# A change to a kernel

A Trainium2 kernel in Tile. Each change is traced through the code before it is run; then its result is given, and at the end why.

## The inputs

From the reference program:

~~~python
D_MODEL = 1024
BATCH = 1
SEQ = 512
DEPTH = 1
GRID_W = 64
HEAD_DIM = 64
NA_HEADS = 8
NA_KH_MAX = 8
NA_KW = 16
NA_QBLK = 16
NA_BAND = 2 * NA_KW
NA_W = NA_HEADS * HEAD_DIM
GQA_HEADS = 8
GQA_KV_HEADS = 2
GQA_QBLK = 128
ROPE_THETA = 10000.0
GQA_Q_W = GQA_HEADS * HEAD_DIM
GQA_KV_W = GQA_KV_HEADS * HEAD_DIM
MEM_TOKENS = 256
MEM_HEADS = 4
MEM_HEAD_DIM = 128
MEM_W = MEM_HEADS * MEM_HEAD_DIM
N_BRANCH = 3
BRANCH_WIDTH = 512
GATE_W = N_BRANCH * D_MODEL
IN_W = 3 * NA_W + GQA_Q_W + 2 * GQA_KV_W + MEM_W + GATE_W
N_EXPERTS = 16
EC_CAPACITY_FACTOR = 2
D_FF_EXPERT = 1024
LN_EPS = 1e-5
RMS_EPS = 1e-6
DN_ALPHA = (2 * DEPTH) ** 0.25
DN_BETA = (8 * DEPTH) ** -0.25
NEG_INF = -1e30
kernel_name = "hybrid_natten_gqa_mem_ec_moe_deepnorm"
_drawn_inputs = setup_inputs
def setup_inputs(seed: int = 0) -> dict:
    key = jax.random.key(seed)
    ks = jax.random.split(key, 20)
    def nrm(k, shape, scale):
        return jax.random.normal(k, shape, jnp.float32) * scale
    return {
        "x": nrm(ks[0], (BATCH, SEQ, D_MODEL), 1.0),
        "mem": nrm(ks[1], (BATCH, MEM_TOKENS, D_MODEL), 1.0),
        "w_in": nrm(ks[2], (DEPTH, D_MODEL, IN_W), D_MODEL ** -0.5),
        "b_gate": nrm(ks[3], (DEPTH, GATE_W), 0.1),
        "na_rpb": nrm(ks[4], (DEPTH, NA_HEADS, 2 * NA_KH_MAX - 1, 2 * NA_KW - 1), 0.05),
        "gqa_q_gain": 1.0 + nrm(ks[5], (DEPTH, HEAD_DIM), 0.1),
        "gqa_k_gain": 1.0 + nrm(ks[6], (DEPTH, HEAD_DIM), 0.1),
        "w_mem_kv": nrm(ks[7], (DEPTH, D_MODEL, 2 * MEM_W), D_MODEL ** -0.5),
        "w_branch": nrm(ks[8], (DEPTH, N_BRANCH, BRANCH_WIDTH, D_MODEL), BRANCH_WIDTH ** -0.5),
        "w_out": nrm(ks[9], (DEPTH, D_MODEL, D_MODEL), D_MODEL ** -0.5 * DN_BETA),
        "ln1_g": 1.0 + nrm(ks[10], (DEPTH, D_MODEL), 0.1),
        "ln1_b": nrm(ks[11], (DEPTH, D_MODEL), 0.02),
        "w_router": nrm(ks[12], (DEPTH, D_MODEL, N_EXPERTS), D_MODEL ** -0.5),
        "w_gate_up": nrm(ks[13], (DEPTH, N_EXPERTS, D_MODEL, 2 * D_FF_EXPERT), D_MODEL ** -0.5),
        "w_down": nrm(ks[14], (DEPTH, N_EXPERTS, D_FF_EXPERT, D_MODEL), D_FF_EXPERT ** -0.5 * DN_BETA),
        "ln2_g": 1.0 + nrm(ks[15], (DEPTH, D_MODEL), 0.1),
        "ln2_b": nrm(ks[16], (DEPTH, D_MODEL), 0.02),
    }
def setup_inputs(seed=0):
    import zlib
    import numpy as np
    out = dict(_drawn_inputs(seed))
    spreads = {}
    factors = {'b_gate': 8.0,
     'na_rpb': 26.693,
     'gqa_q_gain': 8.0,
     'gqa_k_gain': 8.0,
     'ln1_b': 2.799,
     'ln2_b': 2.869}
    for name, (base, spread) in spreads.items():
        noise = np.random.default_rng([zlib.crc32(name.encode()), seed]).standard_normal(out[name].shape)
        drawn = base * np.exp(spread * noise) if base else spread * noise
        out[name] = __import__('jax').numpy.asarray(drawn.astype(out[name].dtype))
    for name, factor in factors.items():
        out[name] = (out[name] * factor).astype(out[name].dtype)
    return out
~~~

## The kernel

This version passes the check below. Parts that the changes do not touch are left out, as marked.

~~~python
import math
from contextlib import ExitStack
import concourse.bass as bass
import concourse.tile as tile
from concourse import mybir
from concourse.masks import make_identity
from concourse._compat import with_exitstack
F32 = mybir.dt.float32
F32R = mybir.dt.float32r
F16 = mybir.dt.float16
I32 = mybir.dt.int32
AF = mybir.ActivationFunctionType
# ... lines 13 to 15 left out
P = 128
D = 1024
S = 512
KD = 8
NT = 4
# ... lines 21 to 37 left out
def _blocks():
# ... lines 39 to 46 left out
    blocks, i, r = [], 0, 0
# ... lines 48 to 64 left out
def layer_kernel(ctx: ExitStack, tc: tile.TileContext, xt, xn, first0, wu, bgate, rpb, gains, wrt,
# ... lines 66 to 68 left out
    def dump(name, ap):
        if name in dbg:
            nc.sync.dma_start(dbg[name], ap)
    cp = ctx.enter_context(tc.tile_pool(name="cp", bufs=1))
    rp = ctx.enter_context(tc.tile_pool(name="rp", bufs=1))
    sp = ctx.enter_context(tc.tile_pool(name="sp", bufs=4))
    ps = ctx.enter_context(tc.tile_pool(name="ps", bufs=1, space=PSUM))
    ctx.enter_context(tc.manual_schedule())
    def R(tag, shape, name, dt=F32, bufs=None):
        return rp.tile(shape, dt, name=name, tag=tag, bufs=bufs)
    PS_BUFS = {"mm": 3, "S": 2, "T": 2, "Y": 1}
    def PB(tag, name, shape=(P, 512)):
        return ps.tile(list(shape), F32, name=name, tag=tag, bufs=PS_BUFS[tag])
    def small(shape, name, dt=F32, bufs=2):
        return sp.tile(shape, dt, name=name, tag=name, bufs=bufs)
    def hi_lo(hi, lo, src, ref=None):
        nc.scalar.copy(hi, src)
        hi = hi if ref is None else ref
        nc.vector.tensor_tensor(lo, src, hi.bitcast(F32), op=ALU.subtract)
# ... lines 88 to 94 left out
    def rsqrt_col(var, scale):
        v, hv, y, a = (small([P, 1], n) for n in ("rq_v", "rq_h", "rq_y", "rq_a"))
        nc.gpsimd.tensor_scalar(v, var, scale, LN_EPS, op0=ALU.mult, op1=ALU.add)
# ... lines 98 to 104 left out
    att = []
    def twin(tag):
        if tag not in twins:
            if tag == "raw":
                t = R("raw", [P, 2, 1024], "raw_twin")
            else:
                if not att:
                    att.append(R("Q7", [P, 4, 1024], "att_twin"))
                t = att[0][:, 0:2] if tag == "P" else att[0][:, 2:4]
            twins[tag] = [t, 0]
        t = twins[tag]
        t[1] += 1
        return t[0][:, (t[1] - 1) % 2]
    def both_pt(pattern, **kw):
# ... lines 119 to 134 stand in the diff
        def __init__(self):
            self.nd = 0
            self.ns = 0
            self.used = 0
            self.raw = {}
            self.hl = {}
        def _dma(self):
            i = self.nd
            if 2 <= i < 10:
                if i in (2, 6):
                    self.wide = R("Q4" if i == 2 else "Q5", [P, 4, 1024], f"raw{i}")
                t = self.wide[:, (i - 2) % 4]
            else:
                t = twin("raw")
# ... lines 149 to 151 left out
            for f in after.pop(i, ()):
                f()
        def _split(self):
# ... lines 155 to 157 left out
            raw = self.raw.pop(i)
# ... lines 159 to 163 left out
            hi_lo(hi, lo, raw)
            self.hl[i] = (hi, lo)
            self.ns += 1
        def prefetch(self, n=2):
            while self.ns < min(N_UNITS, self.used + n):
                self._split()
            while self.nd < min(N_UNITS, self.ns + self.AHEAD_DMA):
                self._dma()
        def take(self, n=1):
            while self.ns < self.used + n:
                self._split()
            r = [self.hl.pop(self.used + j) for j in range(n)]
            self.used += n
            return r
    after = {}
    ws = Stream()
    fr = R("Q2", [P, 4096], "first")
    fh = R("M", [P, 4096], "firsth", F32R)
    fl = R("Q6", [P, 4096], "firstl", F32R)
# ... lines 183 to 189 left out
    class Mem:
        def __init__(self, t):
            self.t = t
# ... lines 193 to 196 left out
    xh = R("G0", [P, KD, S], "xh", F32R)
    xl = R("G1", [P, KD, S], "xl", F32R)
# ... lines 199 to 203 left out
    ws.nd = 2
# ... lines 205 to 209 left out
    ws.hl[0] = ws.hl[1] = None
    ws.ns = 2
    def split_x(c):
        hi_lo(xh[:, 2 * c:2 * c + 2], xl[:, 2 * c:2 * c + 2], xr[:, 2 * c:2 * c + 2])
    ident = cp.tile([P, P], F32, name="ident")
# ... lines 215 to 255 left out
    def t_unit(acc, u, rh, rl, low_last=False):
# ... lines 257 to 266 left out
    def n_chunk(acc, us, ah, al, m, hooks={}):
        c = slice(m * P, (m + 1) * P)
        for k in range(KD):
            hooks.get(k, lambda: None)()
            h = us[k // 4][0].rearrange("p (k c) -> p k c", k=4)[:, k % 4]
            lo = us[k // 4][1].rearrange("p (k c) -> p k c", k=4)[:, k % 4]
# ... lines 273 to 275 left out
    def wide_part(acc, u, kp, ah, al, m):
        c = slice(m * P, (m + 1) * P)
        h, lo = (x.rearrange("p (k c) -> p k c", k=2) for x in u)
        for k in range(2):
            kk = 2 * kp + k
            nc.tensor.matmul(acc, ah[:, kk, c], h[:, k], start=(kk == 0), stop=False)
            nc.tensor.matmul(acc, ah[:, kk, c], lo[:, k], start=False, stop=False)
            nc.tensor.matmul(acc, al[:, kk, c], h[:, k], start=False, stop=(kk == KD - 1))
    def first_rows(accs):
        for k in range(2):
            for m in range(2):
                nc.tensor.matmul(accs[m], mem_at(fr, k)[:, m * P:m * P + P], first_w(fr, k), start=(k == 0), stop=False)
        for k in range(2, 4):
            for a, b in ((fh, fh), (fl, fh), (fh, fl)):
                for m in range(2):
                    nc.tensor.matmul(accs[m], mem_at(a, k)[:, m * P:m * P + P], first_w(b, k), start=False, stop=False)
    def late_rows(accs, u, kp):
        h, lo = (x.rearrange("p (k c) -> p k c", k=2) for x in u)
        for a, b in ((memh, h), (meml, h), (memh, lo)):
            for k in range(2):
                for m in range(2):
                    nc.tensor.matmul(accs[m], a[:, 2 * kp + k, m * P:m * P + P], b[:, k], start=False,
                                     stop=(kp == 3 and k == 1 and b is lo))
    ST = {}
    def g_mem():
        zz = R("Q3", [P, 4, 1024], "mkvzs")
        ST["A5"] = zz[:, 0:2]
# ... lines 303 to 310 stand in the diff
            acc = PB("mm", f"mk{h}")
            t_unit(acc[:, :256], u, memh, meml)
            split_x(h)
            yield
            nc.vector.tensor_copy(mk[:, h], acc[:, :256])
        def q_item(h):
            u, = ws.take()
            ws.prefetch()
            acc = PB("mm", f"qm{h}")
            t_unit(acc, u, xh, xl)
            yield
            nc.scalar.activation(qm[:, h], acc, AF.Copy, scale=1.0 / math.sqrt(128.0))
        def v_items():
            accs = [PB("mm", f"mv{m}") for m in range(2)]
            ws.take(2)
            for a, b in ((1536, 2304), (2304, 3072), (3072, 4096)):
                first_split(a, b)
            first_rows(accs)
            yield
            for kp in range(2, 4):
                ws.prefetch(1)
                if kp == 3:
                    hi_lo(*(t[:, :1536].rearrange("p (k c) -> p k c", k=2)[:, :, :256] for t in (fh, fl, fr)))
                    ws.prefetch(2)
                u, = ws.take()
                late_rows(accs, u, kp)
                yield
            for m in range(2):
                nc.scalar.copy(mv[:, m], accs[m])
        yield from v_items()
        for h in range(4):
            yield from k_item(h)
        for h in range(4):
            yield from q_item(h)
    bg = []
    def then(*fs):
        return lambda: [f() for f in fs]
    def rope_stages(q, zs, nh, which):
        nt, m0 = (NT, 0) if which else (2, 2 * q - 2)
        n = nt * nh
        z = zs.rearrange("p m (h f) -> p (m h) f", f=64)
# ... lines 352 to 358 stand in the diff
            nc.scalar.activation(sq, z, AF.Square)
        def s2():
            nc.vector.tensor_reduce(ss, sq, axis=AX.X, op=ALU.add)
            nc.vector.tensor_scalar(ss, ss, 1.0 / 64.0, RMS_EPS, op0=ALU.mult, op1=ALU.add)
            rsqrt(rs, ss, small([P, n], f"sh{n}", bufs=1), small([P, n], f"sa{n}", bufs=1))
        def s3():
            nc.vector.tensor_tensor(z, z, rs[:, :, None].to_broadcast([P, n, 64]), op=ALU.mult)
            nc.vector.tensor_tensor(z, z, gain_t[:, which, None, :].to_broadcast([P, n, 64]), op=ALU.mult)
        def s4():
            z2 = zs.rearrange("p m (h i two) -> p m h i two", i=32, two=2)
            u2 = sqf[:, :n * 64].rearrange("p (m h i two) -> p m h i two", m=nt, i=32, two=2)
            t2 = t.rearrange("p (m h i two) -> p m h i two", m=nt, i=32, two=2)
            d2 = zr.rearrange("p (m h i two) -> p m h i two", m=nt, i=32, two=2)
# ... lines 372 to 376 left out
            for i, op in enumerate((ALU.subtract, ALU.add)):
                nc.gpsimd.tensor_tensor(d2[:, :, :, :, i], t2[:, :, :, :, i], u2[:, :, :, :, i], op=op)
        def heads_T(pairs, each=True):
            tp = PB("mm", f"rT{q}{pairs[0]}", (P, len(pairs), nt, P))
            zc = zr.rearrange("p (m c) -> p m c", m=nt)
            for i, pair in enumerate(pairs):
                for m in range(nt):
                    nc.tensor.transpose(tp[:, i, m], zc[:, m, pair * P:(pair + 1) * P], ident)
            return [tp[:, i].rearrange("p m c -> p (m c)") for i in range(len(pairs))] if each else tp
        tk = []
        def sk(g):
            if g == 0:
                tk.extend(heads_T((0,)))
            src = tk[0][g * 64:g * 64 + 64]
            for o in (0, 64):
                nc.scalar.copy(khh[o:o + 64, g], src)
            for o in (0, 64):
                nc.vector.tensor_tensor(klo[o:o + 64, g], src, khh[o:o + 64, g].bitcast(F32), op=ALU.subtract)
        def sq_(g):
# ... lines 396 to 398 left out
            d = [ST["qs"][g].rearrange("p (i h) t -> p h i t", h=2)[:, h, :, m0 * P:(m0 + 2) * P] for h in range(2)]
            for h in range(2):
                nc.scalar.copy(d[h][hb:hb + 64], src[h])
            for h in range(2):
                nc.vector.tensor_tensor(d[h][lb:lb + 64], src[h], d[h][hb:hb + 64].bitcast(F32), op=ALU.subtract)
        khh, klo = ST["khh"], ST["klo"]
        if which:
            return [s1, s2, s3, s4, lambda: sk(0), lambda: sk(1)]
        return [s1, s2, s3, s4, lambda: sq_(0), lambda: sq_(1)]
    def g_gqa():
        kk = R("Q6", [P, 4, S], "kk", F32R)
# ... lines 410 to 421 stand in the diff
            ws.prefetch(2 if m == NT - 1 else 1)
# ... lines 423 to 433 stand in the diff
                    us += ws.take()
                    ws.prefetch(2 if kp < 2 else 3 - kp)
                for i in range(2):
                    wide_part(accs[i], us[kp], kp, xh, xl, 2 * q - 2 + i)
                if q == 2 and kp % 2:
                    ws.prefetch(1 + kp // 2)
                yield
            for i in range(2):
                nc.scalar.copy(zs[:, i], accs[i])
            rope.append(rope_stages(q, zs, 8, 0))
            if q == 1:
# ... lines 445 to 465 stand in the diff
        nc.sync.dma_start(vs[64:128], v[0:64, 1:4])
    def gate_piece(g, j, dst):
        u, = ws.take()
        ws.prefetch()
        acc = PB("mm", f"gate{g}{j}")
        t_unit(acc, u, xh, xl)
        return lambda: nc.scalar.activation(dst, acc, AF.Tanh, bias=bg_t[:, g * 8 + j:g * 8 + j + 1], scale=0.5)
    def proj_piece(u, jj, yh, yl, nm):
        acc = PB("mm", nm)
        h = u[0].rearrange("p (k c) -> p k c", k=4)[:, :, jj * P:(jj + 1) * P]
        lo = u[1].rearrange("p (k c) -> p k c", k=4)[:, :, jj * P:(jj + 1) * P]
        t_piece(acc, lambda k: h[:, k], lambda k: lo[:, k], yh, yl, 4)
        return acc
    def g_branch(g, first, pre=None):
        if first:
            ST["macc"] = R("M", [P, KD, S], "macc")
        macc = ST["macc"]
        for jp in range(4):
            th = []
            for jj in range(2):
                t = R("t", [P, S], f"th{g}{jp}{jj}", bufs=2)
                th.append(t)
                ev = gate_piece(g, 2 * jp + jj, t)
                yield
                ev()
            u, = ws.take()
            ws.prefetch()
            for jj in range(2):
                j = 2 * jp + jj
                acc = proj_piece(u, jj, *ST[f"y{g}"], f"pr{g}{j}")
                yield
                if first:
                    nc.vector.scalar_tensor_tensor(macc[:, j], th[jj], 1.0, acc, op0=ALU.add, op1=ALU.mult)
                else:
                    tmp = R("tmp", [P, S], f"tm{g}{j}", bufs=2)
                    nc.vector.scalar_tensor_tensor(tmp, th[jj], 1.0, acc, op0=ALU.add, op1=ALU.mult)
                    nc.gpsimd.tensor_tensor(macc[:, j], macc[:, j], tmp, op=ALU.add)
            if pre:
                yield from pre(jp)
    def g_na_qk(hp):
        if hp == 0:
            nq = R("Q1", [P, 6, S], "nqk", F32R)
            ST["nqk"], ST["nklo"] = nq[:, 0:4], nq[:, 4:6]
        st, klo = ST["nqk"], ST["nklo"]
        for i in range(2):
            u, = ws.take()
            ws.prefetch()
# ... lines 513 to 515 left out
            for h in range(2):
# ... lines 517 to 524 left out
                else:
# ... lines 526 to 528 left out
                    for o in (hb, lb):
                        nc.vector.tensor_tensor(klo[o:o + 64, h], src, k[o:o + 64].bitcast(F32), op=ALU.subtract)
    def g_na_gates():
        sg = R("Q4", [P, KD, S], "sg")
        ST["sg"] = sg
        for j in range(8):
            ev = gate_piece(0, j, sg[:, j])
            yield
            ev()
    def recip_norm(pt, sm, heads):
        rc = small([P, 2], "rc")
        nc.vector.reciprocal(rc, sm)
        for h in range(2):
            nc.vector.tensor_scalar(heads(h), heads(h), rc[:, h:h + 1], None, op0=ALU.mult)
    class MemUnit:
        def __init__(self, hp, m):
            self.hp, self.m = hp, m
        def S(self):
            self.s = PB("S", f"ms{self.hp}{self.m}", (P, 2, 256))
            for h in range(2):
                nc.tensor.matmul(self.s[:, h], ST["qmT"][:, 2 * self.hp + h, self.m * P:(self.m + 1) * P],
                                 ST["mkT"][:, 2 * self.hp + h], start=True, stop=True)
        def soft(self):
            self.p = twin("P")[:, :512].rearrange("p (h c) -> p h c", h=2)
            nm = small([P, 2], "nm")
            self.sm = small([P, 2], "sm")
            nc.vector.tensor_reduce(nm, self.s, axis=AX.X, op=ALU.max, negate=True)
            for h in range(2):
                nc.scalar.activation(self.p[:, h], self.s[:, h], AF.Exp, bias=nm[:, h:h + 1],
                                     accum_out=self.sm[:, h:h + 1])
        def norm(self):
            recip_norm(self.p, self.sm, lambda h: self.p[:, h])
        def T(self):
            self.t = PB("T", f"mt{self.hp}{self.m}", (P, 4, P))
            for i in range(4):
                nc.tensor.transpose(self.t[:, i], self.p[:, i // 2, (i % 2) * P:(i % 2 + 1) * P], ident)
        def tev(self):
            self.pt = twin("PT")[:, :512].rearrange("p (k c) -> p k c", k=4)
            nc.vector.tensor_copy(self.pt, self.t)
        def PV(self):
            self.y = PB("Y", f"my{self.hp}{self.m}", (P, 2, P))
            for h in range(2):
                hh = 2 * self.hp + h
                for kc in range(2):
                    nc.tensor.matmul(self.y[:, h], ST["mv"][:, kc, hh * P:(hh + 1) * P], self.pt[:, 2 * h + kc],
                                     start=(kc == 0), stop=(kc == 1))
        def yev(self):
# ... lines 576 to 581 stand in the diff
        def S(self):
            self.s = []
            for h in range(2):
                g = self.hp // 2
                tok = slice(self.m * P, (self.m + 1) * P)
                q = ST["qs"][g][:, 2 * (self.hp % 2) + h, tok]
                s = PB("S", f"gs{self.hp}{self.m}{h}")
                nc.tensor.matmul(s, q, ST["khh"][:, g], start=True, stop=False)
                nc.tensor.matmul(s, q, ST["klo"][:, g], start=False, stop=True)
                self.s.append(s)
        def soft(self):
            self.p = twin("P").rearrange("p (h c) -> p h c", h=2)
            self.sm = small([P, 2], "sm")
            nm = small([P, 2], "nm")
            for h in range(2):
                nc.vector.tensor_reduce(nm[:, h:h + 1], self.s[h], axis=AX.X, op=ALU.max, negate=True)
# ... lines 598 to 627 stand in the diff
            for c in range(8):
                p0 = bq * 64 + c
                nc.sync.dma_start(bf[p0:p0 + 57:8], bass.AP(
                    tensor=rpb.tensor, offset=rpb.offset + 2 * hp * 8 * 63 + 15 - 8 * bq - c,
                    ap=[[64 * 63, 8], [63, 16], [1, 48]]))
        if hp % 2 == 0:
            bm = R("Q4", [P, 2, 3, 256], f"bm{hp}")
        else:
            bm = ST["b01"][:, 2:4].rearrange("p a n -> p (a n)")[:, :1536].rearrange("p (h t n) -> p h t n", h=2, t=3)
        for ty in range(3):
            for h in range(2):
# ... lines 639 to 643 left out
        ST[f"bm{hp}"] = bm
    class NaUnit:
        BLK = (0, 1, 3, 4)
        def __init__(self, hp, cp2):
            self.hp, self.cp2 = hp, cp2
            self.id = f"{hp}{cp2}"
        def S(self):
            self.s = [PB("S", f"ns{self.id}{h}", (P, 2, 256)) for h in range(2)]
            for i in range(2):
                cb = 2 * self.cp2 + i
                k0 = self.BLK[cb] * 64
                q = [ST["nqk"][:, h, cb * P:(cb + 1) * P] for h in range(2)]
                for h in range(2):
                    nc.tensor.matmul(self.s[h][:, i], q[h], ST["nqk"][:, 2 + h, k0:k0 + 256], start=True, stop=False)
                for h in range(2):
                    nc.tensor.matmul(self.s[h][:, i], q[h], ST["nklo"][:, h, k0:k0 + 256], start=False, stop=True)
        def soft(self):
            self.p = twin("P").rearrange("p (h i c) -> p h i c", h=2, i=2)
            nm = small([P, 2, 2], "nm4")
            self.sm = small([P, 2, 2], "sm4")
            bm = ST[f"bm{self.hp}"]
            for h in range(2):
                nc.vector.tensor_tensor(self.p[:, h], self.s[h], bm[:, h, self.cp2:self.cp2 + 2], op=ALU.add)
                nc.vector.tensor_reduce(nm[:, h], self.p[:, h], axis=AX.X, op=ALU.max, negate=True)
                for i in range(2):
                    nc.scalar.activation(self.p[:, h, i], self.p[:, h, i], AF.Exp, bias=nm[:, h, i:i + 1],
                                         accum_out=self.sm[:, h, i:i + 1])
        def norm(self):
            rc = small([P, 2, 2], "rc4")
            nc.vector.reciprocal(rc, self.sm)
            for h in range(2):
                for i in range(2):
                    nc.vector.tensor_scalar(self.p[:, h, i], self.p[:, h, i], rc[:, h, i:i + 1], None, op0=ALU.mult)
        def T(self):
            self.t = [PB("T", f"nt{self.id}{h}", (P, 4, P)) for h in range(2)]
            for h in range(2):
                for i in range(2):
                    for kc in range(2):
                        nc.tensor.transpose(self.t[h][:, 2 * i + kc], self.p[:, h, i, kc * P:(kc + 1) * P], ident)
        def tev(self):
            self.pt = twin("PT").rearrange("p (h k c) -> p h k c", h=2, k=4)
            nc.vector.tensor_copy(self.pt[:, 0], self.t[0])
            nc.scalar.copy(self.pt[:, 1], self.t[1])
        def PV(self, nxt):
            self.y = PB("Y", f"ny{self.id}", (P, 4, P))
            for cb in range(4):
                pt = (self, nxt)[cb // 2].pt
                for kc in range(2):
                    if cb in (0, 3):
                        vt = ST["v_na"][:, (0, 0, 0, 2)[cb] + kc]
                    else:
                        vt = ST["v_shift"][:, cb - 1 + kc]
                    for h in range(2):
                        hh = 2 * self.hp + h
                        nc.tensor.matmul(self.y[h * 64:h * 64 + 64, cb], vt[:, hh * 64:hh * 64 + 64],
                                         pt[:, h, 2 * (cb % 2) + kc], start=(kc == 0), stop=(kc == 1))
        def yev(self):
            yh, yl = ST["y0"]
# ... lines 702 to 712 stand in the diff
                return False
            if u:
                u.S()
            two = len(b or ()) == 2
            if two:
                b[0].PV(b[1])
            if a:
                a.T()
            if b and isinstance(b[0], MemUnit):
                b[0].PV()
                two = True
            if u:
                u.soft()
            if a:
                a.tev()
            if u:
                u.norm()
            if two:
                b[0].yev()
# ... lines 732 to 737 left out
    at = Attn()
    def run(gen, every=0.0, delay=0):
        acc = -every * delay
        for _ in gen:
            acc += every
            while acc >= 1.0:
                acc -= 1.0
                at.step()
            if bg:
                bg.pop(0)()
    class Ring:
        def __init__(self):
            self.blocks = _blocks()
            self.n = self.row = 0
            self.t, self.at, self.home = {}, {}, {}
            self.busy = set()
            self.free_at_end = []
        def load(self):
            tag, h, keys = self.blocks[self.n]
            n = len(keys)
            src = wx[self.row:self.row + P * n].rearrange("(p j) (h c) -> p (j h) c", j=n, h=2)
            if tag[0] == "X":
# ... lines 760 to 770 left out
                self.at[key] = (tag, 0)
# ... lines 772 to 778 left out
            for j, key in enumerate(keys):
                t = [full[:, 2 * j + i] for i in range(2)]
                self.t[key] = t
                self.at[key] = (tag, h + j)
# ... lines 783 to 785 left out
        def upto(self, n):
            while self.n < min(n, len(self.blocks)):
# ... lines 788 to 790 left out
        def get(self, *key):
            return self.t.pop(key)
        def done(self, *key):
            tag, h = self.at[key]
            self.busy.discard((tag, h))
            if self.n == len(self.blocks):
                if not self.busy & {(tag, 0), (tag, 1)}:
                    self.free_at_end.append(tag)
                return
            while self.n < len(self.blocks):
                tag, h, keys = self.blocks[self.n]
# ... lines 802 to 804 left out
    ring = Ring()
    for i in range(4):
        after[N_UNITS - 14 + 2 * i] = [lambda: ring.more(4)]
    vs_t = R("VS", [P, 2, 1024], "ropesq")
    run(g_mem())
    dump("mkT", ST["mkT"])
    ym = R("Q1", [P, 8, S], "ym", F32R)
    ST["y2"] = (ym[:, 0:4], ym[:, 4:8])
    at.add([MemUnit(hp, m) for hp in range(2) for m in range(NT)])
    run(g_gqa(), 0.85)
    at.drain()
# ... lines 816 to 830 stand in the diff
    def between(jp):
        while at.units:
            at.step()
        if jp < 3:
            na_bias(jp + 1)
            yield from g_na_qk(jp + 1)
            at.add([NaUnit(jp + 1, i) for i in range(2)])
    run(g_branch(1, False, between), 0.5)
    wtmp = R("bf", [P, 6, 64], "wtmp")
    wb_t = wtmp[:, 0:2].rearrange("p a (k e) -> p (a k) e", e=NEXP)
    ones_f = wtmp[:, 2:4].rearrange("p a b -> p (a b)")
# ... lines 842 to 853 left out
    def router_sums():
        wps.append(PB("mm", "wps")[:, :2 * NEXP])
# ... lines 856 to 860 left out
    bg.extend([lambda: None, router_scale, lambda: None, router_sums, router_centre])
    run(g_na_gates(), 1.0)
    at.drain()
    dump("ynh", ST["y0"][0].bitcast(F32))
    dump("macc", ST["macc"])
    rt, rt1 = (R("t", [P, 8, 64], n, bufs=2) for n in ("rt", "rt1"))
# ... lines 867 to 875 left out
    mp = [R(tag, [P, 2, KD, 256], f"mp{i}", F32R) for i, tag in enumerate(("G1", "G0"))]
    macc = ST["macc"]
    def g_na_proj():
        late = []
        for jp in range(4):
            u, = ws.take()
            for jj in range(2):
# ... lines 883 to 885 left out
                tmp = R("tmp", [P, S], f"tm0{j}", bufs=2)
# ... lines 887 to 996 left out
    def r_back(m, copy=nc.scalar.copy):
# ... lines 998 to 1017 left out
    def wo_part(acc, m, u, kp, c, n, ks=(0, 1)):
        h, lo = (x.rearrange("p (k c) -> p k c", k=2) for x in u)
        mh, ml = (mp[m // 2][:, i, :, (m % 2) * P:(m % 2 + 1) * P] for i in range(2))
        for k in ks:
            kk = 2 * kp + k
# ... lines 1023 to 1025 left out
    accs = [PB(("mm", "mm", "mm", "S")[m], f"wo{m}") for m in range(NT)]
    for kp in range(4):
# ... lines 1028 to 1033 left out
    us = ws.take(2)
# ... lines 1035 to 1038 left out
        acc = PB("S", f"woc{m}{c}")
        for kp in range(4):
# ... lines 1041 to 1198 left out
    GU, HT, YP = {}, {}, {}
# ... lines 1200 to 1242 left out
    def down(e):
# ... lines 1244 to 1272 left out
        yh, yl = YP[pr]
# ... lines 1274 to 1325 left out
        for mp in range(2):
# ... lines 1327 to 1330 left out
        for mp in range(2):
            a = acc_half(mp, h)
            nc.vector.scalar_tensor_tensor(a, a, DN_ALPHA / X_SCALE, g, op0=ALU.mult, op1=ALU.mult)
        for mp in range(2):
            a = acc_half(mp, h)
            nc.vector.scalar_tensor_tensor(a, b, DN_ALPHA, a, op0=ALU.mult, op1=ALU.add)
    def combine(pr, half):
        yh, yl = YP[pr]
# ... lines 1339 to 1449 left out
    def own_norm(e, y, t):
        s6 = small([P, 6], "own_s", bufs=1)
        mv, ev = (small([P, 3], n, bufs=1) for n in ("own_m", "own_e"))
# ... lines 1453 to 1602 left out
def _perm(a):
    return a.reshape(8, 8, 8, -1).swapaxes(0, 1).reshape(512, -1)
def _down_slots(w):
    import numpy as np
    a = w.reshape(NEXP, 4, 2, 128, 1024).swapaxes(2, 3).reshape(NEXP, 4, 128, 2048).copy()
    return a
def _expert_rows(wgu, wdn):
    import numpy as np
    dn = _down_slots(wdn)
    unit = {"gu": lambda e, k: wgu[e, k * P:(k + 1) * P], "dn": lambda e, k: dn[e, k]}
    return np.concatenate([np.stack([unit[t](e, k) for t, e, k in keys], 1).reshape(-1, 2048) for _, _, keys in _blocks()])
# ... lines 1614 to 1629 left out
def _prep(inp):
    import numpy as np
    f = np.float32
    x = np.asarray(inp["x"])[0]
    xp = _perm(x)
    w_in = np.asarray(inp["w_in"])[0]
    w_mem = np.asarray(inp["w_mem_kv"])[0]
    w_br = np.asarray(inp["w_branch"])[0]
    w_out = np.asarray(inp["w_out"])[0]
    def tu(w, c):
        return w[:, c:c + 128].reshape(8, 128, 128).swapaxes(0, 1).reshape(128, 1024)
    def nu(w, c, h):
        return w[h * 512:(h + 1) * 512, c:c + 256].reshape(4, 128, 256).swapaxes(0, 1).reshape(128, 1024)
# ... lines 1643 to 1649 stand in the diff
    units = [wide(w_mem, 512, kp) for kp in range(4)] + mk(0) + mk(1) + mk(2) + mk(3) + qm(0) + qm(1) + qm(2) + qm(3)
    units += [nu(w_in, 2048, h) for h in range(2)]
    units += [wide(w_in, 1536, kp) for kp in range(4)]
    for jp in range(4):
        units += [gate(2, 2 * jp), gate(2, 2 * jp + 1), pu(2, jp)]
    units += [wide(w_in, 1024, kp) for kp in range(4)]
    qk = lambda hp: [tu(w_in, hp * 128), tu(w_in, 512 + hp * 128)]
    units += qk(0)
    for jp in range(4):
        units += [gate(1, 2 * jp), gate(1, 2 * jp + 1), pu(1, jp)]
        if jp < 3:
            units += qk(jp + 1)
    units += [gate(0, j) for j in range(8)]
    units += [pu(0, jp) for jp in range(4)]
    units += [wide(w_out, o * 512, kp) for o in range(2) for kp in range(4)]
    assert len(units) == N_UNITS
# ... lines 1666 to 1671 left out
    csn = csn.reshape(4, 128, 2, 32).swapaxes(0, 1)
# ... lines 1673 to 1681 left out
    before = (orig[:, None] <= orig[None, :]).astype(np.float16)
# ... lines 1683 to 1686 left out
    memt = np.asarray(inp["mem"])[0].T.reshape(8, 128, 256).swapaxes(0, 1)
    return {
        "xt": xp.T.reshape(8, 128, 512).swapaxes(0, 1),
        "xn": xp.reshape(4, 128, 1024).swapaxes(0, 1),
        "first0": np.concatenate([np.concatenate([memt[:, :4], np.concatenate(units[:2], 1).reshape(128, 4, 512)], -1).reshape(128, 3072),
                                  memt[:, 4:].reshape(128, 1024)], 1),
        "wu": np.stack(units),
        "bgate": np.asarray(inp["b_gate"])[0].reshape(24, 128).T,
# ... lines 1695 to 1704 left out
def kernel(**inputs):
# ... lines 1706 to 1711 left out
    for name in _ORDER:
        a = np.ascontiguousarray(prep[name])
        arrays[f"in_{name}"] = a
        args.append(nc.dram_tensor(f"in_{name}", a.shape, mybir.dt.from_np(a.dtype), kind="ExternalInput").ap())
    args.append(nc.dram_tensor("out_0", (128, 4, 1024), F32, kind="ExternalOutput").ap())
# ... lines 1717 to 1721 left out
~~~

## The check

Each version is built for the chip and then run in the instruction-level simulator with its race detector on. The run must end, and the outputs must be finite and agree with the reference within bounds. A version can fail by a data race, a semaphore race, a deadlock, NaN or inf, wrong values, a read of memory that it has not written, or a refusal by the build. The simulator fills memory that was never written with NaN and refuses most reads of bytes that still belong to an earlier tile. Tile gives a tile its slot at its first write; tiles of one tag take their slots in the order in which the code first writes them, while other ready work may be reordered; a deadlock over slots is found when the kernel is built.

## Change 1, to the kernel above

~~~diff
--- before.py
+++ after.py
@@ -119,16 +119,15 @@
         assert twins["PT"][1] % 2 == 0
         return twins["PT"][0].rearrange(pattern, **kw)
     los = R("Q9", [P, 4, 1024], "los", F32R)
-    NQ, NV = 14, 30
-    wide_v = {}
+    NQ = 14
+    wide_v = []
     def home(i):
-        for n, tag in ((NQ, "M"), (NV, "Q3")):
-            if n + 2 <= i < n + 4:
-                if n not in wide_v:
-                    wide_v[n] = R(tag, [P, 4, 1024], f"whl{n}", F32R)
-                j = 2 * (i - n - 2)
-                return wide_v[n][:, j], wide_v[n][:, j + 1]
-        i = (i - 2 * (i >= NQ + 4) - 2 * (i >= NV + 4)) % 3
+        if NQ + 2 <= i < NQ + 4:
+            if not wide_v:
+                wide_v.append(R("M", [P, 4, 1024], "whl", F32R))
+            j = 2 * (i - NQ - 2)
+            return wide_v[0][:, j], wide_v[0][:, j + 1]
+        i = (i - 2 * (i >= NQ + 4)) % 3
         return los[:, 3] if i == 2 else R("hi", [P, 1024], f"whi{i}", F32R, bufs=2), los[:, i]
     class Stream:
         AHEAD_DMA = 2
@@ -303,8 +302,9 @@
         ST["A6"] = zz[:, 2:4]
         mk = ST["A5"][:, 0].rearrange("p (h t) -> p h t", h=4)
         mv = ST["A6"][:, 0].rearrange("p (m f) -> p m f", m=2)
-        qm = R("Q2", [P, 4, S], "qmT")
-        ST.update(mkT=mk, mv=mv, qmT=qm)
+        qz = R("Q2", [P, 8, S], "qmz")
+        qm = qz[:, :4]
+        ST.update(mkT=mk, mv=mv, qmT=qm, zr=qz[:, :4], zs=[qz[:, 4 + 2 * i:6 + 2 * i].rearrange("p a s -> p (a s)") for i in range(2)])
         def k_item(h):
             u, = ws.take()
             ws.prefetch()
@@ -352,7 +352,7 @@
         sqf, t = ST["rope"]
         sq = sqf[:, :n * 64].rearrange("p (g f) -> p g f", f=64)
         t = t[:, :n * 64]
-        zr = ST["zr"][:, q % 2, :n * 64]
+        zr = ST["zr"].rearrange("p (a b) s -> p a (b s)", a=2)[:, q % 2] if q else ST["kz"]
         ss = small([P, n], f"ss{n}", bufs=1)
         rs = small([P, n], f"rs{n}", bufs=1)
         def s1():
@@ -410,12 +410,13 @@
         qs = R("Q4", [P, 8, S], "qs", F32R)
         ST["b01"] = b01 = R("Q5", [P, 4, 1024], "ropevg")
         b1t = b01[:, 2:4]
-        vg = b1t[:, 0, :512].rearrange("p (m f) -> p m f", m=NT)
-        ST.update(khh=kk[:, 0:2], klo=kk[:, 2:4], vg=vg, qs=(qs[:, 0:4], qs[:, 4:8]),
-                  rope=(vs_t[:, 0], b1t[:, 1]), zr=b01[:, 0:2])
+        vg = R("tmp", [P, NT, P], "vg", bufs=2)
+        vr = b1t.rearrange("p a (j f) -> p (a j) f", f=P)
+        ST.update(khh=kk[:, 0:2], klo=kk[:, 2:4], vr=vr, qs=(qs[:, 0:4], qs[:, 4:8]), ptC=b01[:, 0:2],
+                  rope=(vs_t[:, 0], vs_t[:, 1]), kz=R("tmp", [P, 512], "kz", bufs=2))
         rope = []
         us = ws.take(2)
-        zs = ST["A6"][:, 1, :512].rearrange("p (m c) -> p m c", m=NT)
+        zs = ST["zs"][0][:, :512].rearrange("p (m c) -> p m c", m=NT)
         for m in range(NT):
             acc = PB("mm", f"gk{m}")
             n_chunk(acc[:, :256], us, xh, xl, m)
@@ -423,11 +424,14 @@
             yield
             nc.scalar.copy(zs[:, m], acc[:, :P])
             nc.scalar.copy(vg[:, m], acc[:, P:256])
+        for i in range(4):
+            for r in range(4):
+                nc.sync.dma_start(vr[32 * i:32 * i + 32].rearrange("p (m r) f -> p m r f", r=4)[:, :, r], vg[32 * r:32 * r + 32])
         rope.append(rope_stages(0, zs, 2, 1))
         bg.extend(rope[0][:5])
         us = []
         for q in (1, 2):
-            zs = ST["A5" if q % 2 else "A6"][:, 1].rearrange("p (m c) -> p m c", m=2)
+            zs = ST["zs"][q % 2].rearrange("p (m c) -> p m c", m=2)
             accs = [PB("mm", f"gq{q}{i}") for i in range(2)]
             for kp in range(4):
                 if q == 1:
@@ -445,21 +449,20 @@
                 a = rope[1]
                 bg.extend([then(a[0], rope[0][5])] + a[1:4])
         b = rope[2]
-        bg.extend([lambda: None, lambda: None, a[4], b[0], a[5], b[1], b[2], b[3], lambda: None, lambda: None, b[4], b[5]])
+        bg.extend([lambda: None, lambda: None, then(a[4], b[0]), b[1], b[2], b[3], lambda: None, b[4], a[5], lambda: None, b[5]])
     def g_na_v():
-        v = ST["b01"][:, 0:2].rearrange("p a (b f) -> p (a b) f", f=S)
+        v = R("Q6", [P, NT, S], "v_na")
         ST["v_na"] = v
-        us = ws.take(4)
-        ws.prefetch(0)
+        accs = [PB("mm" if m else "T", f"nv{m}") for m in range(NT)]
+        for kp in range(4):
+            u, = ws.take()
+            ws.prefetch()
+            for m in range(NT):
+                wide_part(accs[m], u, kp, xh, xl, m)
+                if m % 2:
+                    yield
         for m in range(NT):
-            acc = PB("mm", f"nv{m}")
-            for kp in range(4):
-                wide_part(acc, us[kp], kp, xh, xl, m)
-                if kp == 1 and m:
-                    ws.prefetch((0, 1, 1, 2)[m])
-                if kp % 2:
-                    yield
-            nc.scalar.copy(v[:, m], acc)
+            nc.scalar.copy(v[:, m], accs[m])
         vs = R("VS", [P, 3, S], "v_shift")
         ST["v_shift"] = vs
         nc.sync.dma_start(vs[0:64], v[64:128, 0:3])
@@ -576,6 +579,12 @@
             yh, yl = ST["y2"]
             d = (slice(None), slice(2 * self.hp, 2 * self.hp + 2), slice(self.m * P, (self.m + 1) * P))
             hi_lo(yh[d], yl[d], self.y)
+    def recip_both(p, sm):
+        rc = small([P, 2], "rc")
+        nc.vector.reciprocal(rc, sm)
+        nc.vector.tensor_scalar(p[:, 0], p[:, 0], rc[:, 0:1], None, op0=ALU.mult)
+        nc.scalar.activation(p[:, 1], p[:, 1], AF.Copy, scale=rc[:, 1:2])
+    PT = []
     class GqaUnit:
         def __init__(self, hp, m):
             self.hp, self.m = hp, m
@@ -598,30 +607,65 @@
                 nc.scalar.activation(self.p[:, h], self.s[h], AF.Exp, bias=nm[:, h:h + 1],
                                      accum_out=self.sm[:, h:h + 1])
         def norm(self):
-            recip_norm(self.p, self.sm, lambda h: self.p[:, h])
-        def T(self):
-            self.t = []
-            for h in range(2):
-                t = PB("T", f"gt{self.hp}{self.m}{h}", (P, 4, P))
-                for kc in range(4):
-                    nc.tensor.transpose(t[:, kc], self.p[:, h, kc * P:(kc + 1) * P], ident)
-                self.t.append(t)
-        def tev(self):
-            self.pt = twin("PT").rearrange("p (h k c) -> p h k c", h=2, k=4)
-            nc.vector.tensor_copy(self.pt[:, 0], self.t[0])
-            nc.scalar.copy(self.pt[:, 1], self.t[1])
-        def PV(self, nxt):
-            self.y = PB("Y", f"gy{self.hp}{self.m}", (P, 2, 256))[:, 0]
-            kvh = self.hp // 2
-            pt = both_pt("p u (h k c) -> p h k u c", h=2, k=4)
-            for kc in range(4):
-                for h in range(2):
-                    nc.tensor.matmul(self.y[h * 64:h * 64 + 64], ST["vg"][:, kc, kvh * 64:kvh * 64 + 64],
-                                     pt[:, h, kc], start=(kc == 0), stop=(kc == 3))
+            recip_both(self.p, self.sm)
+        def blocks(self, parts):
+            if not PT:
+                att_pt = att[0][:, 2:4].rearrange("p a b -> p (a b)")
+                pc = ST["ptC"].rearrange("p a b -> p (a b)")
+                for t, n in ((R("Q3", [P, 4096], "ptA"), 8), (att_pt, 4), (pc, 4)):
+                    PT.append((t.rearrange("p (j u q) -> p j u q", j=n, q=32), n))
+            u = 8 * (self.hp % 2) + 2 * self.m
+            j0 = 0
+            for i, (t, n) in enumerate(PT):
+                if i in parts:
+                    nc.vector.transpose(t[:, :, u:u + 2].rearrange("p j h q -> p h j q"),
+                                        self.p.rearrange("p h (j q) -> p h j q", q=32)[:, :, j0:j0 + n])
+                j0 += n
+    class GqaValues:
+        def __init__(self, g):
+            self.g = g
+        def part(self, parts):
+            if 0 in parts:
+                self.y = [PB(t, f"gy{self.g}{i}")[:, :256] for i, t in enumerate(("T", "T", "Y", "mm"))]
+            j = 0
+            for i, (t, n) in enumerate(PT):
+                for k in range(n):
+                    if i in parts:
+                        for c in range(2):
+                            for r in range(4):
+                                q = slice(32 * r, 32 * r + 32)
+                                nc.tensor.matmul(self.y[r][c * 64:c * 64 + 64], ST["vr"][q, j, self.g * 64:self.g * 64 + 64],
+                                                 t[q, k, 8 * c:8 * c + 8].rearrange("p u q -> p (u q)"),
+                                                 start=(j == 0), stop=(j == 15))
+                    j += 1
         def yev(self):
-            yh, yl = ST["y1"]
-            d = (slice(None), self.hp, slice(self.m * P, (self.m + 2) * P))
-            hi_lo(yh[d], yl[d], self.y)
+            for r in (3, 0, 1, 2):
+                yh, yl = (t[:, 2 * self.g:2 * self.g + 2].rearrange("p h (m r q) -> p m h r q", r=4, q=32)[:, :, :, r]
+                          for t in ST["y1"])
+                hi_lo(yh, yl, self.y[r].rearrange("p (m h q) -> p m h q", m=NT, h=2))
+    def gqa_plan():
+        us = [GqaUnit(2 * g + c, 2 * mp + i) for g in range(2) for mp in range(2) for c in range(2) for i in range(2)]
+        y = [GqaValues(g) for g in range(2)]
+        wait = []
+        def unit(u, *mid):
+            u.S()
+            for f in mid:
+                f()
+            u.soft()
+            if wait and len(mid) == 0:
+                wait.pop(0).blocks((0, 1, 2))
+            u.norm()
+            wait.append(u)
+        def two(parts):
+            for u in wait:
+                u.blocks(parts)
+        plan = [lambda u=u: unit(u) for u in us[:9]]
+        plan.append(lambda: unit(us[9], lambda: y[0].part((0,))))
+        plan.append(lambda: (y[0].part((1, 2)), two((0,))))
+        plan.append(lambda: (us[10].S(), y[0].yev(), two((1, 2)), wait.clear(), us[10].soft(), us[10].norm(), wait.append(us[10])))
+        plan += [lambda u=u: unit(u) for u in us[11:]]
+        plan.append(lambda: wait.pop(0).blocks((0, 1, 2)))
+        return plan, lambda: (y[1].part((0, 1, 2)), y[1].yev())
     def na_bias(hp):
         bf = R("bf", [P, 2, 8, 48], f"bf{hp}")
         for bq in range(2):
@@ -702,11 +746,14 @@
             hi_lo(yh[:, self.hp], yl[:, self.hp], self.y.rearrange("p b c -> p (b c)"))
     class Attn:
         def __init__(self):
-            self.units = []
+            self.units, self.plan = [], []
             self.pipe = [None, None]
         def add(self, us):
             self.units += us
         def step(self):
+            if self.plan:
+                self.plan.pop(0)()
+                return True
             u = self.units.pop(0) if self.units else None
             a, b = self.pipe
             if u is None and a is None and b is None:
@@ -816,15 +863,14 @@
     dump("ymh", ST["y2"][0].bitcast(F32))
     yg = R("Q2", [P, 8, S], "yg", F32R)
     ST["y1"] = (yg[:, 0:4], yg[:, 4:8])
-    at.add([GqaUnit(hp, m) for mp in range(2) for hp in range(4) for m in (2 * mp, 2 * mp + 1)])
-    bg.extend([lambda: None, lambda: None])
+    at.plan, gqa_end = gqa_plan()
     run(g_branch(2, True), 1.0, 4)
     run(g_na_v(), 1.0)
     at.drain()
+    gqa_end()
     na_bias(0)
     run(g_na_qk(0))
     at.add([NaUnit(0, i) for i in range(2)])
-    dump("vg", ST["vg"]); dump("v_na", ST["v_na"])
     dump("ygh", ST["y1"][0].bitcast(F32))
     yn = R("Q3", [P, 8, S], "yn", F32R)
     ST["y0"] = (yn[:, 0:4], yn[:, 4:8])
@@ -1643,7 +1689,8 @@
     def wide(w, c, kp):
         return w[kp * 256:(kp + 1) * 256, c:c + 512].reshape(2, 128, 512).swapaxes(0, 1).reshape(128, 1024)
     def pu(g, jp):
-        return w_br[g][:, jp * 256:(jp + 1) * 256].reshape(4, 128, 256).swapaxes(0, 1).reshape(128, 1024)
+        w = w_br[g].reshape(2, 2, 2, 64, 1024).swapaxes(1, 2).reshape(512, 1024) if g == 1 else w_br[g]
+        return w[:, jp * 256:(jp + 1) * 256].reshape(4, 128, 256).swapaxes(0, 1).reshape(128, 1024)
     gate = lambda g, j: tu(w_in, 2816 + g * 1024 + j * 128)
     mk = lambda h: [tu(w_mem, h * 128)]
     qm = lambda h: [tu(w_in, 2304 + h * 128)]
~~~

### Trace

1. Hunks in order.
 - `home`: drops the wide pair on "Q3" for units 32 and 33, so the index shift is now 2 for all i >= 18.
 - `g_mem`: `qz` [P,8,S] on "Q2" holds `qmT`/`zr` (the first four rows) and the two `zs` buffers.
 - `rope_stages`: `zr` comes from `ST["zr"]`, or from `kz` for q=0.
 - `g_gqa`: `vg` and `kz` sit on "tmp", and `vr` is filled by 16 DMAs. The `bg` list is reordered.
 - `g_na_v`: `v` sits on "Q6", with four accumulators (one "T", three "mm").
 - GqaUnit: 32x32 VectorE transposes into `PT`. GqaValues: row-tiled matmuls into banks "T","T","Y","mm".
 - `gqa_plan` and `Attn.plan`: a list of steps replaces the pipe for GQA.
 - Main: `at.plan, gqa_end = gqa_plan()`, two padding entries of `bg` gone, `gqa_end()` after the drain.
 - `pu`: rows of branch 1 permuted.

2. `home`. Units 30 to 33 are now taken one at a time. After `take` and `ws.prefetch()` the live units are u and the next two, which makes three. The ring is (i-2)%3, so units 30, 31, 32 and 33 get 1, 2, 0 and 1. Unit 33 reuses the place of unit 30 and is split only after `take` of unit 31, when the matmuls of unit 30 are already written in the code. It closes on that count of three.

3. Banks in `g_na_v`. Could "mm" (3) or "T" (2) run out? The value banks `gy00`, `gy01` (T), `gy02` (Y) and `gy03` (mm) open in plan entry 9 and are read by `y[0].yev()` in entry 11. `g_branch(2, True)` has 4*(2+2) = 16 yields. With `-every * delay` = -4, the first step falls at yield 5, so entries 9 to 11 fall at yields 14 to 16. `gate27`, `gy03` and `pr26` fill the three mm slots, and `pr27` takes the slot of `gate27` after its `ev()`. The nv tiles come after `yev`. Entries 12 to 17 fall at yields 1 to 6 of the eight in `g_na_v` and use only "S" and SBUF. `gqa_end()` opens T, T, Y, mm after the four copies out. The bank count holds.

4. Row tiles. `q = slice(32 * r, 32 * r + 32)` gives four row tiles, and the Trainium skill's PSUM page says that row tiles must not write one bank at the same time. Each r has its own `self.y[r]`, in its own tile. The halves c*64 lie in different quadrants, so a start in one does not clear bits of the other. No conflict arises here.

5. Buffers reused.
 - `yg` on "Q2" is first written at plan entry 11, yield 16 of the branch. The last reader of `qz` is the last rope stage, whose place is counted below.
 - `ptA` on "Q3" follows `mkvzs`, whose mem readers finish in the drain.
 - `v` on "Q6" follows `kk`, whose last reader is `us[15].S()` in entry 16, before the copies.
 - `kz` and `vg` use the two "tmp" buffers, and branch 2 with `first` takes no "tmp".

 These orders hold in the code.

6. Rope order against the new unit order: does `qs` hold each token block when a unit reads it? `sq_` writes columns `m0 * P:(m0 + 2) * P`, with m0 = 2q-2. So b[4] (q=2, g=0) writes `qs[0]` columns 256:512, a[4] writes `qs[0]` 0:256, a[5] writes `qs[1]` 0:256 and b[5] writes `qs[1]` 256:512. `us` runs over g, mp, c, i: `us[0..3]` are g=0 tokens 0:256, `us[4..7]` are g=0 tokens 256:512, `us[8..11]` are g=1 tokens 0:256, and `us[12..15]` are g=1 tokens 256:512.

7. Count of `bg`. `run` calls `at.step()` first and then `bg.pop(0)()` at each yield. In `g_gqa` the first four yields (m) find `bg` empty. Then `rope[0][:5]` enters, and the four yields of q=1 pop s1 to s4. At the end of q=1 four more enter, giving [sk(0), a0+sk(1), a1, a2, a3], and the four yields of q=2 pop the first four. One entry, a3, remains. Then the new list of 11 enters.

8. Pops in `g_branch(2, True)`:
 - yield 1: a3
 - yields 2, 3: nothing
 - yield 4: a4 and b0
 - yield 5: b1
 - yield 6: b2
 - yield 7: b3
 - yield 8: the empty lambda
 - yield 9: b4
 - yield 10: a5
 - yield 11: empty
 - yield 12: b5

 Steps: plan entry n runs at yield 5+n, before the pop of that yield.
 - `us[0]` at yield 5 needs a4 (yield 4): met.
 - `us[4]` at yield 9 needs b4. The step precedes the pop at the same yield, so the read is written first.
 - `us[8]` at yield 13 needs a5 (yield 10): met.
 - `us[12]` runs in `g_na_v` and needs b5 (yield 12): met.

9. Could the hidden `drain` shift the count by popping `bg`? `g_gqa` has 12 yields at 0.85, so 10 steps. Eight MemUnits plus a pipe of two need 10 steps, so the drain after it has nothing left to step through. The old order had slack: its ninth unit, the first with m=2, ran at yield 13 against b4 at yield 12. The new order moves the first m=2 unit four steps earlier and b4 only three, so the slack of one becomes none.

10. What does `us[4].S()` read? `GqaUnit(0, 2)`: `q = ST["qs"][0][:, 0, 256:384]`. The only writer of these columns is `sq_(0)` for q=2, that is b[4], which is written afterwards. The tile `qs` on "Q4" already has its slot through the writes of a4, and Q4 held `raw2`, a weight buffer, earlier. These bytes were never written under `qs`. The order of tracing gives this read no earlier producer to wait on, and the later write by b[4] must wait for the read.

11. Remaining places. In `blocks` the transposes are SBUF to SBUF in 32x32 blocks, which VectorE does. `scale=rc[:, 1:2]` is a per-partition operand, allowed on ScalarE. `pu` reorders branch rows to match heads of the [c, h] layout: half c of the partitions holds hp=2g+c and slot h its head, so row order (g, h, c, 64) agrees with the swapaxes. Nothing else fails on the printed lines.

12. Weighing. The read in step 10 precedes its write in the code itself, so it is met on every schedule, and it lands on bytes that belong to the earlier `raw2` tile or were never written. The forecast is a refused read of memory that the tile does not yet hold, at the fifth GQA unit, ahead of any comparison of values.

Verdict before the run: it reads memory that it has not written, or goes out of bounds (chance of passing: 6 in 100).

### Result

The version read memory that it had not written, or went out of bounds.

~~~text
RuntimeError: Attempt to read data for sbuf tensor qs_450 (id: 40) accessed memory that's potentially conflicting with
  - raw2_81 (line 78, id: 13)
~~~

## Trying a fix

Step 10 already found it: qs_450 is the "Q4" tile that `us[4].S()` reads in columns 256:384, and raw2_81 is the earlier owner of those bytes. A repair must place `b[4]` at yield 8 or earlier; swapping it with the empty lambda there moves no other stage.

~~~diff
--- before.py
+++ after.py
@@ -450,5 +450,5 @@
                 bg.extend([then(a[0], rope[0][5])] + a[1:4])
         b = rope[2]
-        bg.extend([lambda: None, lambda: None, then(a[4], b[0]), b[1], b[2], b[3], lambda: None, b[4], a[5], lambda: None, b[5]])
+        bg.extend([lambda: None, lambda: None, then(a[4], b[0]), b[1], b[2], b[3], b[4], lambda: None, a[5], lambda: None, b[5]])
     def g_na_v():
         v = R("Q6", [P, NT, S], "v_na")
~~~

With the swap, `b[4]` writes `qs[0]` columns 256:512 at yield 8, and `us[4].S()` reads them at yield 9. The stage `b[3]` still precedes it, and `a[5]` and `b[5]` keep yields 10 and 12, ahead of `us[8]` and `us[12]`. The "mm" bank of `b[4]` is taken one yield earlier, beside one pending accumulator. What remains is a fault hidden so far, chiefly in the 32x32 transposes or the row-tiled value matmuls. Chance of passing: 84 in 100.

The patched version passed the check.

The run confirms the swap: `us[4]` now reads columns that `b[4]` has written. It cures the fault; the patched version was not run on a chip. It gives up the empty yield between `b[3]` and `b[4]`. "A repair must place `b[4]` at yield 8 or earlier" is too strong: holding `us[4]` back past `b[4]` in `plan` also orders them. The forecast's "mm" bank of `b[4]` is a guess at left-out lines of `sq_`.

## Why change 1 failed

The rule comes from the check: the simulator refuses most reads of bytes that were never written, or that still belong to an earlier tile. A producer popped from `bg` must therefore come before its unit in the code, and `run` steps the unit first at each yield. Before the change the producer had one yield to spare. A chip would be harmed too: by the code's order the scores of `us[4]` use stale weights as queries.

The trace in hindsight. The forecast was right. Step 5's "whose mem readers finish in the drain" does not fit the ten steps counted in step 9, by which the mem units end inside `g_gqa`; the order that step 5 concludes holds all the same. Steps 6 to 8 decided the case and step 10 drew the finding.

The first result settles step 12's two possibilities in favour of `raw2`. It comes from the run, after a build that found no deadlock over slots, which agrees with the bank count of step 3. It judges neither the values from the ring of step 2 nor those from step 11. The patched version keeps every unit at its yield, so step 3's count stands for it as well. It passed the check, so no second fault showed there.

To carry over. When a change reorders units fed by a background list, count the yield at which each unit reads and the yield at which its producer is popped, and at a tie look at which the loop calls first.
